# Two-layer diffusion transformer with modulated token mixers and gated feed-forward

A Trainium2 kernel in Tile, and a series of changes to it. Each change is traced through the code, then its result is given.

The kernel runs two transformer layers over 1024 image tokens, held as two chunks of 512, and 256 context tokens. Large matmuls split each fp32 operand into a high and a low part and add three products in one PSUM group, and `Seven` forms the image feed-forward from seven block products. ScalarE and VectorE, with GPSIMD for part of the work, make the splits, norms and gates, while DMAs issued mainly from the sync queue bring in weights and spill activations to DRAM. Buffers come from tagged pools whose slots pass from tile to tile in the order of first writes. The framework orders engines through the accesses to each tile, and part of layer 1 runs in a manually fixed order.

## The inputs

The reference program's inputs, by name, type and shape:

~~~text
x: float32 [1, 1024, 1024]
c: float32 [1, 1024]
ctx: float32 [1, 256, 1024]
c_ctx: float32 [1024]
ada_w: float32 [2, 1024, 6144]
ada_b: float32 [2, 6144]
norm_mix: float32 [2, 1024]
norm_ffn: float32 [2, 1024]
norm_final: float32 [1024]
ffn_in: float32 [2, 1024, 5632]
ffn_out: float32 [2, 2816, 1024]
ab_in: float32 [1, 1024, 1600]
ab_out: float32 [1, 1024, 1024]
mla_q_norm: float32 [1, 256]
mla_kv_norm: float32 [1, 256]
mla_wq_b: float32 [1, 256, 768]
mla_wkv_b: float32 [1, 256, 1024]
cmlp_v_norm: float32 [1, 512]
cmlp_ws: float32 [1, 4, 128, 128]
cmlp_bs: float32 [1, 4, 128]
cd_in: float32 [1, 1024, 2304]
cd_out: float32 [1, 1024, 1024]
ret_decay_fwd: float32 [1, 4]
ret_decay_bwd: float32 [1, 4]
ret_norm: float32 [1, 512]
swa_sink: float32 [1, 8]
~~~

## The kernel

This version passes the check below. Parts that the changes do not touch are left out, as marked.

~~~python
import math
from contextlib import ExitStack
import numpy as np
import concourse.bass as bass
import concourse.tile as tile
from concourse import mybir
from concourse.masks import make_identity
F32 = mybir.dt.float32
F32R = mybir.dt.float32r
BF16 = mybir.dt.bfloat16
AF = mybir.ActivationFunctionType
ALU = mybir.AluOpType
AX = mybir.AxisListType
PSUM = bass.MemoryType.PSUM
DRAM = bass.MemoryType.DRAM
P = 128
D = 1024
KB = D // P
SEQ = 1024
CTX = 256
HID = 2816
NJ = HID // P
EPS = 1e-6
NEG = -1e30
CH = [(0, 512), (512, 512), (1024, 256)]
MLA_SCALE = (128 + 64) ** -0.5
SWAP = [(i + 16) % 32 for i in range(32)]
SHIFT_M, SCALE_M, GATE_M, SHIFT_F, SCALE_F, GATE_F = range(6)
def f32(ap):
    return ap.bitcast(F32)
def dit(ctx, tc, A, out):
# ... lines 32 to 35 left out
    def pool(stack, name, bufs=1, space=None, side=None):
        kw = dict(name=name, bufs=bufs, reuse_waits="tile")
        if side is not None:
            kw["side"] = side
        if space is not None:
            kw["space"] = space
        if space == DRAM:
            kw.pop("reuse_waits")
        return stack.enter_context(tc.tile_pool(**kw))
    uid = [0]
    def T(p, shape, tag, dt=F32, bufs=None):
        uid[0] += 1
        kw = {} if bufs is None else dict(bufs=bufs)
        return p.tile(list(shape), dt, tag=tag, name=f"{tag}_{uid[0]}", **kw)
# ... lines 50 to 57 left out
    def t2k(tag="t2k"):
        tag = t2a.get(tag, tag)
        return T(t2p[0], [P, 512], tag, F32, t2n[tag])
    def t2_pool(stack, name, t2k=6, acc=3, rstd=2):
        t2p[0] = pool(stack, name)
        t2n.update(t2k=t2k, acc=acc, rstd=rstd)
        t2a.clear()
# ... lines 65 to 71 left out
    EPC = {n: eps[:, i : i + 1] for i, n in enumerate((1, 128, 256, 1024))}
    cols = T(cst, [P, A["cols"].shape[1]], "cols")
    sy.dma_start(cols, A["cols"])
    CO = COL_OFFSETS
# ... lines 76 to 78 left out
    def col(name, n):
        return cols[:, CO[name] : CO[name] + n]
    def split(hi, lo, src, heng="act", leng="dve"):
        if heng == "act":
            ac.activation(hi, src, AF.Identity)
# ... lines 84 to 87 left out
        else:
            po.tensor_tensor(lo, src, f32(hi), op=ALU.subtract)
    def mm3(ps, wh, wl, xh, xl, first, last, more=False):
        te.matmul(ps, wh, xh, start=first, stop=False, skip_group_check=more)
        te.matmul(ps, wl, xh, start=False, stop=False, skip_group_check=more)
        te.matmul(ps, wh, xl, start=False, stop=last, skip_group_check=more)
    cond = {}
    cond["x"] = T(pada, [P, D], "cond_x")
    WI = {"x": 0, "c": 1}
    mods = {}
    parts = {}
    def mod_tile(l, typ):
        if (l, typ) not in mods:
            mods[l, typ] = T(cst, [P, KB, 2], f"md_{l}{typ}")
        return mods[l, typ]
    def mod(l, w, typ, b):
        return mods[l, typ][:, b, WI[w] : WI[w] + 1]
    def ada_cols(l, typ, b0, b1):
        o = CO["ada_b"] + (l * 6 + typ) * KB
        return cols[:, o + b0 : o + b1].unsqueeze(2)
    def ada_scale(l, typ, s, b0, b1):
        if typ in (SCALE_M, SCALE_F):
            g = col("nmix" if typ == SCALE_M else "nffn", 16)[:, l * KB + b0 : l * KB + b1]
            ve.scalar_tensor_tensor(s, s, 1.0, g.unsqueeze(2).to_broadcast(list(s.shape)), op0=ALU.add, op1=ALU.mult)
# ... lines 112 to 132 left out
    mark = [None]
    def ada_bg(n):
        for _ in range(min(n, len(ada_pending))):
            ada_pending.pop(0)()
    def ada_queue(l, typ, whichs):
        for b in range(KB):
            ada_pending.append(lambda b=b: ada_block(l, typ, b, whichs))
        ada_pending.append(lambda: ada_finish(l, typ, len(whichs)))
    class Rms:
        def __init__(self, n, dim, total=0, late=0):
            self.n, self.e = n, EPC[dim]
            self.total = total
            self.ps = T(pp, [P, 512], "ps")[:, :n] if total and total == late else None
            self.acc = None
            self.count, self.early = 0, total - late if late else 99
            self.late = []
            self.summed = False
            self.eng = po
        def add(self, src):
            n = self.n
            self.count += 1
            if self.ps is not None:
                sq = t2k()
                self.last = ac.activation(sq[:, :n], src, AF.Square).ins
                te.matmul(self.ps, ones, sq[:, :n], start=self.count == 1, stop=self.count == self.total)
                return
            if self.acc is None:
                self.acc = t2k("acc")
                self.last = ac.activation(self.acc[:, :n], src, AF.Square).ins
                return
            sq = t2k()
            self.last = ac.activation(sq[:, :n], src, AF.Square).ins
            if self.count > self.early:
                self.late.append(sq)
            else:
                self.eng.tensor_tensor(self.acc[:, :n], sq[:, :n], self.acc[:, :n], op=ALU.add)
        def sums(self):
# ... lines 170 to 176 left out
            self.summed = True
        def finish(self, in_order=False):
            n = self.n
            if not self.summed:
                self.sums()
            ps = self.ps
            r0, t = t2k()[:, :n], t2k()[:, :n]
            with es() if in_order else tc.issue_after(self.last):
                pl = ac.preload_act_table_set("natural_log_exp_and_others").ins
            with es() if in_order else tc.issue_after(pl):
                ac.activation(r0, ps, AF.Ln, bias=self.e)
            ac.activation(r0, r0, AF.Exp, scale=-0.5)
            ac.activation(t, r0, AF.Square)
            ve.scalar_tensor_tensor(t, ps, self.e, t, op0=ALU.add, op1=ALU.mult)
            self.r = t2k("rstd")
            ve.scalar_tensor_tensor(self.r[:, :n], t, -3.0, r0, op0=ALU.add, op1=ALU.mult)
# ... lines 193 to 202 left out
    def act_tile(c, shape, dt=F32R):
        return T(act, shape, "a16" if CH[c][1] == 512 else "a8", dt, 4 if CH[c][1] == 512 else 2)
    def act_pair(c):
        n = CH[c][1]
        return act_tile(c, [P, 8, n]), act_tile(c, [P, 8, n])
    wpools = []
    wnext = [0]
    def dma_after(ins, dst, src):
        with tc.issue_after(ins):
            return sy.dma_start(dst, src).ins
    def load_w(src, leng="pool", after=None):
        wp, bufs, rb = wpools[wnext[0] % len(wpools)]
        wnext[0] += 1
        raw = T(wp, [P, 1024], "raw", bufs=rb)
        if after is None:
            mark[0] = sy.dma_start(raw, src).ins
        else:
            mark[0] = dma_after(after, raw, src)
        hi = T(wp, [P, 1024], "wh", F32R, bufs=bufs)
        lo = T(wp, [P, 1024], "wl", F32R, bufs=bufs)
        split(hi, lo, raw, "act", leng)
        return hi, lo
    def mmk(ps, w, xp, n, order):
        for i, k in enumerate(order):
            ks = slice(k * P, k * P + P)
            mm3(ps[:, :n], w[0][:, ks], w[1][:, ks], xp[0][:, k], xp[1][:, k], i == 0, i == KB - 1)
    deferred = []
    def run_deferred():
        if deferred:
            deferred.pop(0)()
    LATE = [4, 5, 6, 7, 0, 1, 2, 3]
    def mm_blk(w, c, xn, pop=True, order=range(KB)):
        while c not in xn:
            run_deferred()
        ps = T(pp, [P, 512], "ps")
        mmk(ps, w, xn[c], CH[c][1], order)
        if pop:
            run_deferred()
        return ps[:, : CH[c][1]]
    ocd = [T(dram, [P, 8, n], f"oc{c}") for c, (_, n) in enumerate(CH)]
    psA = es()
    pp = pool(psA, "psA", bufs=8, space=PSUM)
# ... lines 245 to 253 left out
    def load_cond(key, name):
        sy.dma_start(cond[key], A[name])
        ac.activation(cond[key], cond[key], AF.Silu)
# ... lines 257 to 271 left out
    MIX = (SCALE_M, SHIFT_M)
# ... lines 273 to 276 left out
    def ada_slot(typ, b):
        t, i = slots[2 * b + MIX.index(typ)]
        return t[:, i]
    def ada_dot(typ, b, which):
        jk = T(pada, [P, 1024], "junk", BF16)
        i = WI[which]
        ve.tensor_tensor_reduce(jk, ada_slot(typ, b), cond[which], op0=ALU.mult, op1=ALU.add, scale=1.0, scalar=0.0,
                                accum_out=mods[0, typ][:, b, i : i + 1])
    def ada_done(typ, which, b0, b1):
        i = WI[which]
        m_ = mods[0, typ][:, b0:b1, i : i + 1]
# ... lines 288 to 306 left out
    def norm_blk(c, b):
        w = "c" if c == 2 else "x"
        rm[c].apply(xs[c][:, b], mod(0, w, SCALE_M, b), mod(0, w, SHIFT_M, b), xn[c][0][:, b], xn[c][1][:, b])
# ... lines 310 to 375 left out
    def u_gelu(c, g):
        ac.activation(u[c][:, g], ups[c, g][:, : CH[c][1]], AF.Gelu_apprx_tanh)
# ... lines 378 to 389 left out
    G = [(0, range(0, 4)), (1, range(4, 8)), (2, range(8, 10))]
# ... lines 391 to 547 left out
    U = {}
# ... lines 549 to 580 left out
    def score(qc, h, s):
# ... lines 582 to 585 left out
        S = T(pps, [P, 1536], "S")
# ... lines 587 to 620 left out
    def pv(qc, h):
# ... lines 622 to 635 left out
        del U[qc, h]
    def load_act(c, srcd, order=range(8)):
        n = CH[c][1]
        hi, lo = act_pair(c)
        for b in order:
            raw = t2k()
            sy.dma_start(raw[:, :n], srcd[c][:, b])
            split(hi[:, b], lo[:, b], raw[:, :n])
        return hi, lo
# ... lines 645 to 674 left out
    sA.close()
    def cut(hi, lo, src, bias=None):
        b = 0.0 if bias is None else bias
        ac.activation(hi, src, AF.Identity, bias=b)
        if bias is None:
            ve.tensor_tensor(lo, src, f32(hi), op=ALU.subtract)
        else:
            ve.scalar_tensor_tensor(lo, src, b, f32(hi), op0=ALU.add, op1=ALU.subtract)
    def sub(o, a, b, c):
        ve.scalar_tensor_tensor(o, a, b, c, op0=ALU.add, op1=ALU.subtract)
        return o
    class Halves:
        def __init__(self, p_, *tags, bufs=None):
            self.h = [T(p_, [P, 4, 512], t, F32, (bufs or PXB)[t]) for t in tags]
# ... lines 689 to 694 left out
    PXB = dict(w1=2, rx=1, wo=1)
    def halves(pX):
        return Halves(pX, "w1", "rx"), Halves(pX, "w1", "wo")
    NP = NJ // 2
    NB = -(-NP // 2)
    HI = {n: i for i, n in enumerate(("B11", "B21", "T2", "T3", "T1", "T4", "B22"))}
    SI = {n: i for i, n in enumerate(("S2", "S4", "S3", "S1"))}
    PROD = [("A11", "B11", 0, True, 0, 0), ("A12", "B21", 1, True, 0, 0), ("S2", "T2", 0, False, 0, 4), ("S3", "T3", 1, True, 1, 4),
            ("S1", "T1", 0, False, 1, 4), ("A22", "T4", 1, False, 0, 4), ("S4", "B22", 0, False, 1, 0)]
    STEPS = [(i, b) for i in range(7) for b in range(NB)]
    class Seven:
        def __init__(self, l, xs_, pX, pT, lead):
            self.l, self.x, self.t, self.pX, self.pT, self.lead = l, xs_, {}, pX, pT, lead
            sh = mods[l, SHIFT_F]
            self.sh = [sh[:, k, 0:1] for k in range(KB)]
            d = T(cst, [P, 4, 1], f"dsh{l}")
            ve.tensor_tensor(d, sh[:, 4:8, 0:1], sh[:, 0:4, 0:1], op=ALU.subtract)
            self.d = [d[:, k] for k in range(4)]
            self.xr = [T(dram, [P, 8, 512], f"xr{l}{c}") for c in range(2)]
            self.hd = [T(dram, [P, 7, 2, 512], f"hd{l}{b}") for b in range(NB)]
            self.sd = [T(dram, [P, 4, 2, 512], f"sd{l}{b}") for b in range(NB)]
            self.W1, self.raws, self.pre, self.hid, self.wor, self.ready = {}, {}, {}, {}, {}, {}
            self.nraw, self.t2 = 0, {}
        def spill(self, c, m):
            sy.dma_start(self.xr[c][:, m], self.x[c][:, m])
        def t8(self, shape, dt=F32R):
            return T(self.pT, shape, "tx", dt, 4)
        def alloc(self, name):
# ... lines 723 to 728 left out
        def scaled(self, c, r, k):
            y = self.x[c][:, k]
            ve.scalar_tensor_tensor(y, y, mod(self.l, "x", SCALE_F, k), r.r, op0=ALU.mult, op1=ALU.mult)
        def parts(self, name, at, raws, bias=None):
# ... lines 733 to 747 left out
            todo()
        def first(self, r):
            for k in range(KB):
                self.scaled(0, r, k)
            self.parts("B11", None, lambda k: self.x[0][:, k], lambda k: self.sh[k])
            self.parts("B21", None, lambda k: self.x[0][:, k + 4], lambda k: self.sh[k + 4])
# ... lines 754 to 758 left out
        def t2_raw(self, k):
            self.t2[k] = t2k()
            return sub(self.t2[k], self.x[1][:, k + 4], self.sh[k + 4], self.x[0][:, k])
        def t4_raw(self, k):
            y = self.x[0][:, k + 4]
            return sub(y, y, self.sh[k + 4], self.t2[k])
        def t24_raw(self, k):
            self.t2_raw(k)
            self.t4_raw(k)
        def t3_raw(self, k):
            x1 = self.x[1]
            return sub(x1[:, k], x1[:, k + 4], self.d[k], x1[:, k])
        def second(self, r, at, which=("T2", "T3", "T1", "T4", "B22"), early=False):
            x0, x1, sh = self.x[0], self.x[1], self.sh
            def r2(k):
                self.t1_raw(r, k)
                return self.t2_raw(k)
            do = dict(T2=((lambda k: self.t2[k]) if early else r2,), T3=((lambda k: x1[:, k]) if early else self.t3_raw,), T1=(lambda k: x0[:, k],),
                      T4=((lambda k: x0[:, k + 4]) if early else self.t4_raw,),
                      B22=(lambda k: x1[:, k + 4], lambda k: sh[k + 4]))
            for n in which:
                self.parts(n, at, *do[n])
        def raw8(self, shape):
            i = self.nraw % 3
            self.nraw += 1
            return T(self.pX, shape, "rx", F32, 1) if i == 2 else T(self.pA, shape, "raw", F32, 2)
        def mm4(self, ps, w, wi, t, first, last):
            t = self.t[t]
            for k in range(4):
# ... lines 788 to 793 left out
        def load_fi(self, j):
            if j < NJ:
                self.raws[j] = self.load_into(self.raw8([P, 4, 512]), j)
# ... lines 797 to 805 left out
        def front_1(self, j):
            X = T(pp, [P, 512], "ps")
            self.mm4(X, self.W1[j], 0, "B11", True, True)
            self.pre[j] = [X]
        def front_2(self, j):
            Y = T(pp, [P, 512], "ps")
            self.mm4(Y, self.W1.pop(j), 1, "B21", True, True)
            self.pre[j].append(Y)
        def front_s(self, j):
            s1 = t2k("g0")
            ac.activation(s1, self.pre[j][0], AF.Identity)
            self.pre[j].append(s1)
        def front_3(self, j):
            X, Y, g = self.pre[j]
            ve.tensor_tensor(g, Y, g, op=ALU.add)
            ac.activation(g, g, AF.Silu)
            self.pre[j] = X, g
# ... lines 823 to 830 left out
        def hid_out(self, p, ts_):
            for n, t in ts_:
                sy.dma_start(self.hd[p // 2][:, HI[n], p % 2], t)
# ... lines 834 to 841 left out
        def wo_store(self, p):
            sy.dma_start(self.sd[p // 2][:, :, p % 2], self.wor.pop(p))
# ... lines 844 to 958 left out
    class Back:
        def __init__(self, sv, j, raw):
            self.sv, self.j, self.raw = sv, j, raw
        def comb(self, i, e=ve):
            o, a, b, op = [(3, 2, 3, ALU.add), (2, 0, 2, ALU.subtract), (0, 3, 0, ALU.subtract), (1, 1, 0, ALU.subtract)][i]
            r_ = self.raw
            e.tensor_tensor(r_[:, o : o + 1], r_[:, a : a + 1], r_[:, b : b + 1], op=op)
        def part2(self):
            w = T(self.sv.pA2, [P, 2, 1, 512], "w2", F32R, 2)
            cut(w[:, 0], w[:, 1], self.raw[:, 3:4])
            self.w2 = w[:, 0], w[:, 1]
        def part(self, n):
            w = T(self.sv.pA2, [P, 2, 2, 512], "w34", F32R, 3)
            a = 0 if n == 3 else 2
            cut(w[:, 0], w[:, 1], self.raw[:, a : a + 2])
            setattr(self, f"w{n}", (w[:, 0], w[:, 1]))
    class Block:
        def __init__(self, sv, j, w):
            self.sv, self.j, self.w = sv, j, w
            self.X, self.g0 = sv.pre.pop(j)
        def m6(self):
            self.sv.mm4(self.X, self.w.w3, 0, "T2", False, True)
        def u1(self):
            self.h0 = t2k()
            ac.activation(self.h0, self.X, AF.Identity)
        def m7(self):
            self.Z = T(pp, [P, 512], "ps")
            self.sv.mm4(self.Z, self.w.w4, 0, "T3", True, True)
        def z7(self):
            self.h1 = t2k()
            ac.activation(self.h1, self.Z, AF.Identity)
        def m5(self):
            self.sv.mm4(self.X, self.w.w4, 1, "T1", False, True)
        def c22(self):
            ve.tensor_tensor(self.h1, self.X, self.h1, op=ALU.add)
        def m4(self):
            self.sv.mm4(self.Z, self.w.w2, 0, "T4", False, True)
        def c21(self):
            ve.tensor_tensor(self.h0, self.Z, self.h0, op=ALU.add)
        def gate0(self):
            ve.tensor_tensor(self.h0, self.h0, self.g0, op=ALU.mult)
        def m3(self):
            self.sv.mm4(self.X, self.w.w3, 1, "B22", False, True)
        def gate1(self):
            g1 = t2k("g0")
# ... lines 1004 to 1006 left out
    def seven_pools(stack, l):
        p_ = t2p[0] = pool(stack, f"pA{l}")
        t2n.update(t2k=7, g0=6)
        t2a.update(rstd="g0", acc="g0")
        return p_
    sAda.close()
    psE = es()
    pp = pool(psE, "psE", bufs=8, space=PSUM)
    sX = es()
    pX = pool(sX, "pX0", side="right")
    sA = es()
    pA = seven_pools(sA, 0)
    sC = es()
    pada = pool(sC, "pada0")
    cond["x"] = T(pada, [P, D], "cond_x0")
    cond["c"] = T(pada, [P, D], "cond_c0")
    sT = es()
    pT = pool(sT, "pT0", side="right")
    sL = es()
    pwA = pool(sL, "pwA0")
    x = dict(enumerate(halves(pX)))
    x[2] = T(pA, [P, 8, CTX], "raw", F32, 2)
    def load_x_res(c):
        srcx = A["ctxT"] if c == 2 else A["xT"][c]
        for h in range(2):
            sy.dma_start(x[c][:, 4 * h : 4 * h + 4], srcx[:, 4 * h : 4 * h + 4])
    def which(c):
        return "c" if c == 2 else "x"
    class MixerOut:
        def __init__(self, l, wsrc, leng="pool"):
            self.l, self.wsrc, self.leng = l, wsrc, leng
            self.rm, self.xn, self.w = {}, {}, {}
        def load(self, m):
            self.w[m] = load_w(self.wsrc(m), self.leng)
        def block(self, m, c, acts):
            if c not in self.rm:
                self.rm[c] = Rms(CH[c][1], 1024)
            if m not in self.w:
                self.load(m)
            ps = mm_blk(self.w[m], c, acts, order=LATE)
            xm = x[c][:, m]
            ve.scalar_tensor_tensor(xm, ps, mod(self.l, which(c), GATE_M, m), xm, op0=ALU.mult, op1=ALU.add)
            self.rm[c].add(xm)
        def norm(self, c):
            norm_apply(self.xn, self.rm[c], x[c], c, self.l, SCALE_F, SHIFT_F)
        def sweep(self, cs, acts):
            for m in range(8):
                for c in cs:
                    self.block(m, c, acts)
            self.w = {}
    def norm_apply(xn, r, xc, c, l, sc, sh):
        def later():
            r.finish()
            pair = act_pair(c)
            for b in range(KB):
                r.apply(xc[:, b], mod(l, which(c), sc, b), mod(l, which(c), sh, b), pair[0][:, b], pair[1][:, b])
            xn[c] = pair
        deferred.append(later)
    mo = MixerOut(0, lambda m: A["w_abo"][m])
    mo.w.update(wpre)
    sv = Seven(0, x, pX, pT, 3)
    xc0 = T(dram, [P, 8, CTX], "xc0")
    dc0 = T(dram, [P, 8, CTX], "dc0")
    cw, chid = {}, {}
    def part8(t, src, raw):
        mark[0] = sy.dma_start(raw, src).ins
        cut(t[0], t[1], raw)
        return t
    def load8(src):
        t = sv.t8([P, 2, 1024])
        return part8((t[:, 0], t[:, 1]), src, T(pwA, [P, 1024], "raw", F32, 4))
    def load_m(m):
        mo.w[m] = load8(mo.wsrc(m % KB))
    for m in (2, 3):
        load_m(m)
    acts[2] = load_act(2, ocd, LATE)
    load_x_res(0)
    for m in (4, 5):
        load_m(m)
    load_x_res(2)
    for key, name in (("x", "c"), ("c", "c_ctx")):
        sy.dma_start(cond[key], A[name])
        ac.activation(cond[key], cond[key], AF.Silu)
    for m in range(KB):
        for c in (0, 2):
            mo.block(m, c, acts)
        sv.spill(0, m)
        if m > 1:
            load_m(m + 4)
        if m == 3:
            acts[1] = load_act(1, ocd, LATE)
        if m == 4:
            load_x_res(1)
    sy.dma_start(xc0, x[2])
    mo.w = {m - KB: w for m, w in mo.w.items() if m >= KB}
    def first0():
        mo.rm[0].finish()
        sv.first(mo.rm[0])
    deferred.append(first0)
    mo.norm(2)
    mo.rm[1] = Rms(512, 1024, KB, 2)
    for m in range(KB):
        mo.block(m, 1, acts)
        sv.spill(1, m)
        if m + 4 < KB:
            mo.w[m + 4] = load8(mo.wsrc(m + 4))
        if m in (5, 6):
            cw.setdefault(("fi", 0), []).append(load8(A["w_fi"][0, 0, m - 5]))
    mo.w = {}
    xn = mo.xn
    sL.close()
    sL = es()
    pC = pool(sL, "pC0")
    sv.pA = pA
    couts = [T(pp, [P, 512], "ps") for _ in range(4)]
    def ctx_load(j, what):
        if what == "fi":
            t = act_tile(0, [P, 2, 2, 1024])
            dst = [((t[:, 0, i], t[:, 1, i]), A["w_fi"][0, j, i]) for i in range(2)]
        else:
            t = sv.t8([P, 2, 1024])
            dst = [((t[:, 0], t[:, 1]), A["w_fo"][0, j])]
        cw[what, j] = [part8(d, src, T(pC, [P, 1024], "cr", F32, 3)) for d, src in dst]
    def ctx_in(j):
        ps = T(pp, [P, 512], "ps")
        for i, (hi, lo) in enumerate(cw.pop(("fi", j))):
            for k in range(KB):
                ks = slice(k * P, k * P + P)
                mm3(ps[:, i * CTX : i * CTX + CTX], hi[:, ks], lo[:, ks], xn[2][0][:, k], xn[2][1][:, k], k == 0, k == KB - 1)
        g = t2k()
        ac.activation(g[:, :CTX], ps[:, :CTX], AF.Silu)
        ve.tensor_tensor(g[:, :CTX], g[:, :CTX], ps[:, CTX:], op=ALU.mult)
        h = T(pC, [P, 2, CTX], "ch", F32R, 2)
        cut(h[:, 0], h[:, 1], g[:, :CTX])
        chid[j] = h
    def ctx_out(j):
        hi, lo = cw.pop(("fo", j))[0]
        h = chid.pop(j)
        for m in range(KB):
            ms = slice(m * P, m * P + P)
            ps = couts[m // 2][:, m % 2 * CTX : m % 2 * CTX + CTX]
            mm3(ps, hi[:, ms], lo[:, ms], h[:, 0], h[:, 1], j == 0 and m % 2 == 0, j == NJ - 1, True)
    while 2 not in xn:
        run_deferred()
    ctx_load(1, "fi")
    ada_queue(1, GATE_M, ["x"])
    for j in range(NJ):
        ctx_in(j)
        ctx_load(j, "fo")
        if j + 2 < NJ:
            ctx_load(j + 2, "fi")
        if j:
            ctx_out(j - 1)
        if j == 1:
            mo.rm[1].finish()
        if 2 <= j < 6:
            sv.t1_raw(mo.rm[1], j - 2)
            sv.t3_raw(j - 2)
        if 6 <= j < 10:
            sv.t24_raw(j - 6)
        ada_bg(1 + (j % 3 == 1))
        if j == 10:
            with tc.issue_after(mark[0]):
                sv.load_fi(0)
                sv.load_fi(1)
        if j == NJ - 4:
            sv.pre_w(0, T(pC, [P, 1024], "cr", F32, 3), sv.t8([P, 2, 2, 512]))
        if j >= NJ - 2:
            k = j - NJ + 3
            sv.pre_w(k, T(pC, [P, 1024], "cr", F32, 3), sv.t8([P, 2, 2, 512]))
    sv.second(None, None, ("T2",), True)
    ctx_out(NJ - 1)
    ada_bg(1000)
    sL.close()
    sC.close()
    sM = es()
# ... lines 1183 to 1187 left out
    pW = sv.pA2 = pool(sW, "pW0")
    bk = Back(sv, 0, sv.raws.pop(0))
    sv.second(None, None, ("T3",), True)
    bk.part2()
    for i in range(4):
        bk.comb(i)
    d = T(pW, [P, 8, CTX], "w34", F32, 3)
    for m in range(KB):
        ac.activation(d[:, m], couts[m // 2][:, m % 2 * CTX : m % 2 * CTX + CTX], AF.Identity, scale=mod(0, "c", GATE_F, m))
    sy.dma_start(dc0, d)
    sv.load_fi(2)
    sv.front_s(0)
    bk.part(4)
    bk.part(3)
    sv.front_3(0)
    bl = Block(sv, 0, bk)
    sv.front_s(1)
    sv.second(None, None, ("T1",), True)
    bl.m6()
    bl.m7()
    sv.front_3(1)
    sv.front_s(2)
    bl.u1()
    def at0(name, k):
        if (name, k) == ("T4", 0):
            bl.m5()
        if (name, k) == ("T4", 2):
# ... lines 1215 to 1218 left out
        if (name, k) == ("B22", 1):
            bl.c22()
    sv.second(None, at0, ("T4", "B22"), True)
    sv.load_fi(3)
    sv.main(bl)
# ... lines 1224 to 1228 left out
    for c in range(2):
        sy.dma_start(x[c], sv.xr[c])
    xd = [T(dram, [P, 8, 512], f"xd{c}") for c in range(2)]
    rm1, xn1 = {}, {}
    rm1[0] = Rms(512, 1024, KB, 2)
    rm1[1] = Rms(512, 1024, KB, 3)
    for c in range(2):
# ... lines 1236 to 1255 left out
    def cd_epi(kind, m):
        def epi(_, c, ps):
            o, n = CH[c]
            if kind == "sq":
                raw = sqT[:, m, o : o + n]
            else:
                raw = t2k()[:, :n]
            ac.activation(raw, ps, AF.Identity)
            while pend:
                pend.pop()()
            if kind not in ("sv", "rv", "rg") and c < 2:
                rope(raw, o, n)
            if kind in ("rk", "rq", "rv", "rg"):
                (ac if kind == "rg" else sy).dma_start(zd[kind][:, m, o : o + n], raw)
            elif kind == "sk":
                pend.append(lambda: sk_split(raw, o, n))
            elif kind == "sv":
                deferred.append(lambda: sv_tr(raw, o, n))
        return epi
    epis = [cd_epi(*w) for w in cdw]
    adc = T(pX, [P, 2, 1024], "wo", F32, 1)
    ada_tail = [(typ, b) for typ in (SCALE_F, SHIFT_F, GATE_F) for b in range(KB)]
    def ada_one(typ, b):
        w = T(pX, [P, 2, 1024], "w1", F32, 2)[:, 0]
        sy.dma_start(w.rearrange("p (h n) -> p h n", h=2), A["ada"][1, typ * KB + b].rearrange("h p n -> p h n"))
        m_ = mod_tile(1, typ)
        ve.tensor_tensor_reduce(adc[:, 1], w, adc[:, 0], op0=ALU.mult, op1=ALU.add, scale=1.0, scalar=0.0,
                                accum_out=m_[:, b, 0:1])
        if b == KB - 1:
            m_ = m_[:, :, 0:1]
            ve.tensor_tensor(m_, m_, ada_cols(1, typ, 0, KB), op=ALU.add)
            ada_scale(1, typ, m_, 0, KB)
    wt = {}
    def pre_cd(wi):
        raw = T(pX, [P, 1024], "wo", F32, 1)
        sy.dma_start(raw, A["w_cd"][wi])
        w = T(pX, [P, 2, 1024], "w1", F32R, 2)
        cut(w[:, 0], w[:, 1], raw)
        wt[wi] = w[:, 0], w[:, 1]
    def bg0(i, b):
        if (i, b) == (1, 0):
            t = [T(pX, [P, 8, CTX], "w1", F32, 2) for _ in range(2)]
            sy.dma_start(t[0], xc0)
            sy.dma_start(t[1], dc0)
            ve.tensor_tensor(t[0], t[0], t[1], op=ALU.add)
            r = rm1[2] = Rms(CTX, 1024)
            r.eng = ve
            for k in range(KB):
                r.add(t[0][:, k])
            x.append(t[0])
        if (i, b) == (2, 1):
            norm_apply(xn1, rm1[2], x[2], 2, 1, SCALE_M, SHIFT_M)
            run_deferred()
        if (i, b) == (2, 2):
            sy.dma_start(adc[:, 0], A["c"])
            ac.activation(adc[:, 0], adc[:, 0], AF.Silu)
        if (i, b) >= (2, 3):
            for _ in range(1 + (b == NB - 1)):
                if ada_tail:
                    ada_one(*ada_tail.pop(0))
        if i == 6 and b in (1, 3):
            pre_cd(10 + b // 2)
    def added0(i, c, m, s):
        if i in (1, 5):
            rm1[0].add(x[0][:, m])
        if i in (4, 6):
            rm1[1].add(x[1][:, m])
        if i in (5, 6) and m % 4 == 3:
            sy.dma_start(xd[c][:, m - 3 : m + 1], x[c][:, m - 3 : m + 1])
        if i in (1, 4) and m % 4 == 3:
            sy.dma_start(xd[c][:, m - 3 : m + 1], x[c][:, m - 3 : m + 1])
    def cd_blk(wi, c):
        epis[wi](0, c, mm_blk(wt[wi], c, xn1, False))
    def ended0(i, s):
        if i in (5, 6):
# ... lines 1331 to 1333 left out
            norm_apply(xn1, rm1[c], x[c], c, 1, SCALE_M, SHIFT_M)
            run_deferred()
    sv.out(x, [slice(0, 512)], added0, ended0, bg0)
    xn = xn1
    for wi, c in ((10, 0), (11, 2), (11, 0)):
        cd_blk(wi, c)
    t2p[0] = pT
    t2n["tx"] = 4
    t2a["t2k"] = "tx"
# ... lines 1343 to 1350 left out
    SC = 64 ** -0.5
# ... lines 1352 to 1412 left out
    qs2 = act_tile(2, [P, 2, 8, P])
    def piece(wi, c, load):
        def go():
            if load:
# ... lines 1417 to 1426 left out
    U = {}
# ... lines 1428 to 1437 left out
    def blocks(i):
        lo, hi = max(i - 1, 0), min(i + 1, 7)
        return lo, hi
    def swa_score(i, hp):
# ... lines 1442 to 1447 left out
        for e in range(2):
            h = hp * 2 + e
            S = T(pps, [P, 1024], "S")
# ... lines 1451 to 1503 left out
    V = {}
# ... lines 1505 to 1531 left out
    rq = act_tile(2, [P, 2, SEQ], F32)
    rkc = T(pJ, [P, 2, CTX], "rkc")
    retc = T(pJ, [P, 3 * P + 8], "retc")
    vtc = T(pJ, [P, 2, 512], "vtc")
    ST = act_tile(0, [P, 8, 4, P], F32)
    vtx = act_tile(0, [P, 8, 512], F32)
    vtok = [vtx[:, i] for i in range(8)] + [vtc[:, i] for i in range(2)]
    with tc.high_priority():
        sy.dma_start(retc, A["retc"])
        sy.dma_start(rkc, zd["rk"][:, :, SEQ:])
    def load_j():
        with tc.high_priority():
            sy.dma_start(rk, zd["rk"][:, :, :SEQ])
        sy.dma_start(rq, zd["rq"][:, :, :SEQ])
        sy.dma_start(sg[:, 0, :512], zd["rg"][:, 0, :512])
        sy.dma_start(sg[:, :, 512:], zd["rg"][:, :, 512:SEQ])
    def rg_piece(m):
        ac.activation(sg[:, m, :512], mm_blk(load_w(A["w_cd"][14 + m]), 0, xn), AF.Identity)
    dif, tqf, tqb, tk8 = retc[:, 0:P], retc[:, P : 2 * P], retc[:, 2 * P : 3 * P], retc[:, 3 * P :]
    KS = 64 ** -0.5
    kd8 = T(pJ, [P, 8], "kd8")
    ve.tensor_tensor(kd8, tk8, lg[:, 0:8], op=ALU.mult)
    ac.activation(kd8, kd8, AF.Exp)
    ve.tensor_scalar(kd8, kd8, KS, None, op0=ALU.mult)
    FW, BW = slice(0, 64), slice(64, P)
    Us, kds = {}, {}
    last_rv = [None]
    def st_a(tb):
        rv = T(pJ, [P, 4, P], "rvp", bufs=2)
        with tc.high_priority():
            last_rv[0] = sy.dma_start(rv, zd["rv"][:, :, tb * P : tb * P + P]).ins
        ps = T(pp, [P, 512], "ps")
        for m in range(2):
            src = rk[:, m, tb * P : tb * P + P] if tb < 8 else rkc[:, m, (tb - 8) * P : (tb - 7) * P]
            te.transpose(ps[:, m * P : m * P + P], src, ident)
        kd = T(pJ, [P, 4, 2, 64], "kd", bufs=4)
        kv_ = ps[:, :256].rearrange("p (h d) -> p h d", h=4)
        for f in range(2):
            ve.tensor_tensor(kd[:, :, f], kv_, kd8[:, 4 * f : 4 * f + 4].unsqueeze(2).to_broadcast([P, 4, 64]), op=ALU.mult)
        ps = T(pp, [P, 512], "ps")
        for m in range(4):
            te.transpose(ps[:, m * P : m * P + P], rv[:, m], ident)
        ac.activation(vtok[tb], ps, AF.Identity)
        kds[tb] = kd
    st_a(8)
    sg = T(pJ, [P, 4, SEQ], "sg")
    load_j()
    cdc = T(pJ, [P, 4], "cdc")
    ac.activation(cdc, lg[:, 12:16], AF.Exp, scale=128.0)
    qdf, qdb = T(pJ, [P, 2, P], "qdf"), T(pJ, [P, 2, P], "qdb")
    for hp in range(2):
        ac.activation(qdf[:, hp], tqf, AF.Exp, scale=lg[:, 8 + hp : 9 + hp])
        ac.activation(qdb[:, hp], tqb, AF.Exp, scale=lg[:, 10 + hp : 11 + hp])
    dm = T(pJ, [P, 4, P], "dm")
    dr = T(pJ, [P, 4, P], "dr")
    ve.tensor_scalar(dr[:, 0], dif, 0.0, None, op0=ALU.max)
    ve.tensor_scalar(dr[:, 1], dif, -1.0, 0.0, op0=ALU.mult, op1=ALU.max)
# ... lines 1589 to 1597 left out
    def st_b(tb):
        ps = T(pp, [P, 512], "ps")
        for h in range(4):
            te.matmul(ps[:, h * P : h * P + P], kds[tb][:, h].rearrange("p a d -> p (a d)"), vtok[tb][:, h * P : h * P + P],
                      start=True, stop=True)
        pv_ = ps.rearrange("p (h e) -> p h e", h=4)
        if tb >= 8:
            Us[tb] = T(pJ, [P, 4, P], "us", bufs=2)
            ac.activation(Us[tb], pv_, AF.Identity)
            return
        if tb < 7:
            ac.activation(ST[FW, tb + 1], pv_[FW], AF.Identity)
        if tb > 0:
            ac.activation(ST[BW, tb - 1], pv_[BW], AF.Identity)
    def scan(dst, prev, uu, half):
        for h in range(4):
            ve.scalar_tensor_tensor(dst[half, h], prev[half, h], cdc[half, h : h + 1], uu[half, h], op0=ALU.mult, op1=ALU.add)
    ats = {}
    dmv = dm.rearrange("p (a e) q -> p a e q", e=2)
    def att(c):
        tk = slice(c * P, c * P + P)
        at = T(pJ, [P, 512], "at", bufs=2)
        atv = at.rearrange("p (a e q) -> p a e q", a=2, e=2)
        pse = [T(pp, [P, 512], "ps") for _ in range(2)]
        for hp in range(2):
            for e, a in enumerate((FW, BW)):
                te.matmul(pse[e][:, hp * P : hp * P + P], rk[a, hp, tk], rq[a, hp, tk], start=True, stop=True)
        for e in range(2):
            ve.tensor_tensor(atv[:, :, e], pse[e][:, :256].rearrange("p (a q) -> p a q", a=2), dmv[:, :, e], op=ALU.mult)
        ats[c] = at
    tbo = [8, 0, 9, 7, 1, 6, 2, 5, 3, 4]
    for i, tb in enumerate(tbo):
        if i:
            st_a(tb)
            st_b(tbo[i - 1])
        if i in (0, 3, 6):
            rg_piece(1 + i // 3)
    st_b(tbo[-1])
    for h in range(4):
        dma_after(last_rv[0], x[0][:, 2 * h : 2 * h + 2], xd[0][:, 2 * h : 2 * h + 2])
    for h in range(2):
        ac.activation(sg[:, :, h * 512 : h * 512 + 512], sg[:, :, h * 512 : h * 512 + 512], AF.Silu)
    scan(ST[:, 0], Us[8], Us[9], FW)
    scan(ST[:, 7], Us[9], Us[8], BW)
    def fwd(c):
        scan(ST[:, c], ST[:, c - 1], ST[:, c], FW)
    def bwd(c):
        scan(ST[:, c], ST[:, c + 1], ST[:, c], BW)
# ... lines 1646 to 1649 left out
    scans = [lambda: bwd(2), lambda: fwd(4), lambda: bwd(1), lambda: fwd(5), lambda: bwd(0), lambda: fwd(6), lambda: fwd(7)]
    acts = {}
    def act_late(c):
        acts[c] = act_pair(c)
        for b in range(4, 8):
            raw = t2k()
            sy.dma_start(raw, ocd[c][:, b])
            split(acts[c][0][:, b], acts[c][1][:, b], raw, "act", "pool")
    act_late(0)
    mo = MixerOut(1, lambda m: A["w_cdo"][m], "dve")
    ys, rs = {}, {}
    def y_mm(c):
        tk = slice(c * P, c * P + P)
        qc_ = T(pJ, [P, 4, P], "qcat", bufs=2)
        qv = qc_.rearrange("p (a e) q -> p a e q", e=2)
        for e, a in enumerate((FW, BW)):
            ve.tensor_tensor(qv[FW, :, e], rq[a, :, tk], qdf[a], op=ALU.mult)
            po.tensor_tensor(qv[BW, :, e], rq[a, :, tk], qdb[a], op=ALU.mult)
        ps = T(pp, [P, 512], "ps")
        for h in range(4):
            hs = slice(h * P, h * P + P)
            te.matmul(ps[:, hs], vtok[c][:, hs], ats[c][:, hs], start=True, stop=False)
            te.matmul(ps[:, hs], ST[:, c, h], qc_[:, h], start=False, stop=True)
        y = T(pJ, [P, 512], "kd", bufs=4)
        ac.activation(y, ps, AF.Identity)
        ys[c] = y
    def y_sq(c):
        rs[c] = Rms(512, 128)
        rs[c].add(ys[c])
    def y_post(c):
        y, r = ys[c], rs[c]
        tk = slice(c * P, c * P + P)
        for h in range(4):
            hs = slice(h * P, h * P + P)
            ve.scalar_tensor_tensor(y[:, hs], y[:, hs], col("retn", 4)[:, h : h + 1], r.r[:, hs], op0=ALU.mult, op1=ALU.mult)
        yv = y.rearrange("p (h q) -> p h q", h=4)
        (po if c < 4 else ve).tensor_tensor(yv, yv, sg[:, :, tk], op=ALU.mult)
        o = slice((c % 4) * P, (c % 4) * P + P)
        hi, lo = acts[c // 4]
        split(hi[:, 0:4, o], lo[:, 0:4, o], yv)
    order = [3, 2, 1, 0, 4, 5, 6, 7]
    m = 0
    for i in range(8 + 3):
        if i == 0:
            att(order[0])
        if i < 7:
            att(order[i + 1])
        if i < 8:
            y_mm(order[i])
        for _ in range(2 if i < 2 else 1):
            if scans:
                scans.pop(0)()
        if i == 7:
            act_late(1)
        if 1 < i < 10:
            y_sq(order[i - 2])
        if i > 2:
            rs[order[i - 3]].finish()
            y_post(order[i - 3])
        if i > 6:
            mo.block(m, 0, acts)
            m += 1
    for m in range(m, KB):
        mo.block(m, 0, acts)
    mo.w = {}
    sJ.close()
    sT = es()
    pT = pool(sT, "pT", side="right")
    pwB = pool(sF, "pwB3")
    wpools[:] = [(pwA, 2, 1), (pwB, 2, 2)]
    wnext[0] = 0
    mo.leng = "dve"
    mo.load(0)
    for h in range(4):
        sy.dma_start(x[1][:, 2 * h : 2 * h + 2], xd[1][:, 2 * h : 2 * h + 2])
    mo.load(1)
    LEAD = 5
    sv = Seven(1, x, pX, pT, LEAD)
    for m in range(KB):
        sv.spill(0, m)
    def first():
        mo.rm[0].finish()
        sv.first(mo.rm[0])
    deferred.append(first)
    mo.rm[1] = Rms(512, 1024, KB, 2)
    mo.rm[1].eng = ve
    for m in range(KB):
        mo.block(m, 1, acts)
        sv.spill(1, m)
        if m < LEAD:
            sv.pre_w(m, T(pwB, [P, 1024], "fr", F32, 2), sv.t8([P, 2, 2, 512]) if m else act_tile(2, [P, 2, 2, 512]))
        if m == 0:
            bk = Back(sv, 0, sv.load_into(act_tile(2, [P, 4, 512], F32), 0))
    sM = es()
    sM.enter_context(tc.manual_schedule())
    sv.front_1(0)
    mo.rm[1].sums()
    for j in range(LEAD):
        if j:
            sv.front_1(j)
        sv.front_2(j)
    sF.close()
    sL.close()
    sA = es()
    sv.pA = sv.pA2 = seven_pools(sA, 1)
    sv.load_fi(1)
    sv.load_fi(2)
    sv.front_s(0)
    bk.part2()
    for i in range(4):
        bk.comb(i)
    mo.rm[1].finish(True)
    bk.part(4)
    bk.part(3)
    sv.front_3(0)
    bl = Block(sv, 0, bk)
    plan = {("T2", 0): [lambda: sv.front_s(1)], ("T2", 1): [lambda: sv.front_3(1), lambda: sv.front_s(2)],
            ("T2", 3): [lambda: sv.front_3(2), lambda: sv.front_s(3)], ("T3", 0): [lambda: sv.front_3(3), bl.m6],
            ("T3", 2): [lambda: sv.front_s(4)], ("T1", 0): [lambda: sv.front_3(4), bl.m7, bl.u1], ("T4", 0): [bl.m5],
            ("T4", 2): [bl.z7], ("B22", 0): [bl.m4], ("B22", 1): [bl.c22]}
    def at(name, k):
        for f_ in plan.get((name, k), ()):
            f_()
    sv.second(mo.rm[1], at)
    sv.load_fi(3)
    sv.main(bl)
    sM.close()
    rm1 = {0: Rms(512, 1024, KB, 3)}
    cuts = [slice(0, 256), slice(256, 512)]
    for c in range(2):
# ... lines 1780 to 1810 left out
COL_OFFSETS = {}
def layout(inp):
    f = lambda a: np.ascontiguousarray(np.asarray(a, dtype=np.float32))
    I = {k: np.asarray(v) for k, v in inp.items()}
# ... lines 1815 to 1819 left out
    def feat(w):
        k, m = w.shape
        return f(w.reshape(k // P, P, m).transpose(1, 0, 2))
    R = {}
# ... lines 1824 to 1874 left out
    tk8 = np.concatenate([np.tile((127 - p_)[:, None], (1, 4)), np.tile(p_[:, None], (1, 4))], 1)
    R["retc"] = f(np.concatenate([p_[None] - p_[:, None], np.tile(p_[None] + 1, (P, 1)), np.tile(128 - p_[None], (P, 1)), tk8], 1))
# ... lines 1877 to 1888 left out
    R["ropeC"] = f(np.tile(cs[:, fi].T, (2, 1)))
    R["ropeS"] = f(np.tile((sn[:, fi] * sg).T, (2, 1)))
    return R
def kernel(**inputs):
# ... lines 1893 to 1896 left out
    aps = {
        n: nc.dram_tensor(f"in_{n}_dram", a.shape, mybir.dt.from_np(a.dtype), kind="ExternalInput").ap()
        for n, a in arrays.items()
    }
    out = nc.dram_tensor("out_dram", (2, P, KB, 512), F32, kind="ExternalOutput").ap()
# ... lines 1902 to 1908 left out
~~~

## The check

Each version is built for the chip and then run in the instruction-level simulator with its race detector on. The run must end, and the outputs must be finite and agree with the reference within bounds. A version can fail by a data race (a PSUM bank conflict among them), a semaphore race, a deadlock, NaN or inf, wrong values, a read of memory that it has not written, or a refusal by the build. The simulator fills memory that was never written with NaN and refuses most reads of bytes that still belong to an earlier tile. Tile gives a tile its slot at its first write; tiles of one tag take their slots in the order in which the code first writes them, while other ready work may be reordered; a deadlock over slots is found when the kernel is built.

## Change 1, to the kernel above

This one passes the check and is taken as given; a later change starts from it.

~~~diff
--- before.py
+++ after.py
@@ -210,10 +210,14 @@
     def dma_after(ins, dst, src):
         with tc.issue_after(ins):
             return sy.dma_start(dst, src).ins
+    halves_ = [None, 0]
+    def raw_half():
+        halves_[1] ^= 1
+        return halves_[0][:, halves_[1]]
     def load_w(src, leng="pool", after=None):
         wp, bufs, rb = wpools[wnext[0] % len(wpools)]
         wnext[0] += 1
-        raw = T(wp, [P, 1024], "raw", bufs=rb)
+        raw = T(wp, [P, 1024], "raw", bufs=rb) if rb else raw_half()
         if after is None:
             mark[0] = sy.dma_start(raw, src).ins
         else:
@@ -1020,10 +1024,9 @@
     pada = pool(sC, "pada0")
     cond["x"] = T(pada, [P, D], "cond_x0")
     cond["c"] = T(pada, [P, D], "cond_c0")
-    sT = es()
-    pT = pool(sT, "pT0", side="right")
     sL = es()
     pwA = pool(sL, "pwA0")
+    wpools[:] = [(pwA, 4, 2)]
     x = dict(enumerate(halves(pX)))
     x[2] = T(pA, [P, 8, CTX], "raw", F32, 2)
     def load_x_res(c):
@@ -1064,54 +1067,62 @@
         deferred.append(later)
     mo = MixerOut(0, lambda m: A["w_abo"][m])
     mo.w.update(wpre)
-    sv = Seven(0, x, pX, pT, 3)
-    xc0 = T(dram, [P, 8, CTX], "xc0")
-    dc0 = T(dram, [P, 8, CTX], "dc0")
-    cw, chid = {}, {}
-    def part8(t, src, raw):
-        mark[0] = sy.dma_start(raw, src).ins
-        cut(t[0], t[1], raw)
-        return t
-    def load8(src):
-        t = sv.t8([P, 2, 1024])
-        return part8((t[:, 0], t[:, 1]), src, T(pwA, [P, 1024], "raw", F32, 4))
-    def load_m(m):
-        mo.w[m] = load8(mo.wsrc(m % KB))
     for m in (2, 3):
-        load_m(m)
-    acts[2] = load_act(2, ocd, LATE)
+        mo.load(m)
     load_x_res(0)
+    acts[2] = load_act(2, ocd)
     for m in (4, 5):
-        load_m(m)
+        mo.load(m)
     load_x_res(2)
     for key, name in (("x", "c"), ("c", "c_ctx")):
         sy.dma_start(cond[key], A[name])
         ac.activation(cond[key], cond[key], AF.Silu)
+    sv = Seven(0, x, pX, None, 3)
+    xc0 = T(dram, [P, 8, CTX], "xc0")
+    dc0 = T(dram, [P, 8, CTX], "dc0")
     for m in range(KB):
-        for c in (0, 2):
-            mo.block(m, c, acts)
+        mo.block(m, 0, acts)
+        if m + 2 < KB:
+            for m_ in (m + 2, m + 3):
+                if m_ < KB and m_ not in mo.w:
+                    mo.load(m_)
+        if m == 4:
+            acts[1] = load_act(1, ocd)
+    mo.w = {m: load_w(mo.wsrc(m), "dve") for m in range(2)}
+    load_x_res(1)
+    for m in range(KB):
         sv.spill(0, m)
-        if m > 1:
-            load_m(m + 4)
-        if m == 3:
-            acts[1] = load_act(1, ocd, LATE)
-        if m == 4:
-            load_x_res(1)
-    sy.dma_start(xc0, x[2])
-    mo.w = {m - KB: w for m, w in mo.w.items() if m >= KB}
     def first0():
         mo.rm[0].finish()
         sv.first(mo.rm[0])
     deferred.append(first0)
+    for m in range(KB):
+        mo.block(m, 2, acts)
+        ada_bg(m % 2)
+    sL.close()
+    sT = es()
+    pT = sv.pT = pool(sT, "pT0", side="right")
+    sL = es()
+    pwB = pool(sL, "pwB0")
+    wpools[:] = [(pwB, 2, 0)]
+    halves_[0] = T(pA, [P, 2, 1024], "raw", F32, 2)
+    mo.w = {m: load_w(mo.wsrc(m), "dve") for m in range(2)}
+    sy.dma_start(xc0, x[2])
     mo.norm(2)
     mo.rm[1] = Rms(512, 1024, KB, 2)
+    cw, chid = {}, {}
+    def ctx_part(dst, src, raw):
+        mark[0] = sy.dma_start(raw, src).ins
+        cut(dst[0], dst[1], raw)
+        return dst
     for m in range(KB):
         mo.block(m, 1, acts)
         sv.spill(1, m)
-        if m + 4 < KB:
-            mo.w[m + 4] = load8(mo.wsrc(m + 4))
+        ada_bg(1)
         if m in (5, 6):
-            cw.setdefault(("fi", 0), []).append(load8(A["w_fi"][0, 0, m - 5]))
+            t = sv.t8([P, 2, 1024])
+            cw.setdefault(("fi", 0), []).append(
+                ctx_part((t[:, 0], t[:, 1]), A["w_fi"][0, 0, m - 5], raw_half()))
     mo.w = {}
     xn = mo.xn
     sL.close()
@@ -1126,7 +1137,7 @@
         else:
             t = sv.t8([P, 2, 1024])
             dst = [((t[:, 0], t[:, 1]), A["w_fo"][0, j])]
-        cw[what, j] = [part8(d, src, T(pC, [P, 1024], "cr", F32, 3)) for d, src in dst]
+        cw[what, j] = [ctx_part(d, src, T(pC, [P, 1024], "cr", F32, 3)) for d, src in dst]
     def ctx_in(j):
         ps = T(pp, [P, 512], "ps")
         for i, (hi, lo) in enumerate(cw.pop(("fi", j))):
@@ -1149,7 +1160,9 @@
     while 2 not in xn:
         run_deferred()
     ctx_load(1, "fi")
-    ada_queue(1, GATE_M, ["x"])
+    ada_bg(1000)
+    for typ in (GATE_M, SCALE_F, GATE_F):
+        ada_queue(1, typ, ["x"])
     for j in range(NJ):
         ctx_in(j)
         ctx_load(j, "fo")
@@ -1164,7 +1177,7 @@
             sv.t3_raw(j - 2)
         if 6 <= j < 10:
             sv.t24_raw(j - 6)
-        ada_bg(1 + (j % 3 == 1))
+        ada_bg(1 + (j % 4 == 1))
         if j == 10:
             with tc.issue_after(mark[0]):
                 sv.load_fi(0)
@@ -1197,11 +1210,11 @@
     sy.dma_start(dc0, d)
     sv.load_fi(2)
     sv.front_s(0)
-    bk.part(4)
     bk.part(3)
     sv.front_3(0)
     bl = Block(sv, 0, bk)
     sv.front_s(1)
+    bk.part(4)
     sv.second(None, None, ("T1",), True)
     bl.m6()
     bl.m7()
@@ -1274,7 +1287,7 @@
         return epi
     epis = [cd_epi(*w) for w in cdw]
     adc = T(pX, [P, 2, 1024], "wo", F32, 1)
-    ada_tail = [(typ, b) for typ in (SCALE_F, SHIFT_F, GATE_F) for b in range(KB)]
+    ada_tail = [(SHIFT_F, b) for b in range(KB)]
     def ada_one(typ, b):
         w = T(pX, [P, 2, 1024], "w1", F32, 2)[:, 0]
         sy.dma_start(w.rearrange("p (h n) -> p h n", h=2), A["ada"][1, typ * KB + b].rearrange("h p n -> p h n"))
@@ -1306,13 +1319,11 @@
         if (i, b) == (2, 1):
             norm_apply(xn1, rm1[2], x[2], 2, 1, SCALE_M, SHIFT_M)
             run_deferred()
-        if (i, b) == (2, 2):
+        if (i, b) == (2, 3):
             sy.dma_start(adc[:, 0], A["c"])
             ac.activation(adc[:, 0], adc[:, 0], AF.Silu)
-        if (i, b) >= (2, 3):
-            for _ in range(1 + (b == NB - 1)):
-                if ada_tail:
-                    ada_one(*ada_tail.pop(0))
+        if (i, b) > (2, 3) and b % 2 and ada_tail:
+            ada_one(*ada_tail.pop(0))
         if i == 6 and b in (1, 3):
             pre_cd(10 + b // 2)
     def added0(i, c, m, s):
@@ -1759,8 +1770,8 @@
     for i in range(4):
         bk.comb(i)
     mo.rm[1].finish(True)
+    bk.part(3)
     bk.part(4)
-    bk.part(3)
     sv.front_3(0)
     bl = Block(sv, 0, bk)
     plan = {("T2", 0): [lambda: sv.front_s(1)], ("T2", 1): [lambda: sv.front_3(1), lambda: sv.front_s(2)],
~~~

## Change 2, on top of change 1

~~~diff
--- before.py
+++ after.py
@@ -1319,11 +1319,13 @@
         if (i, b) == (2, 1):
             norm_apply(xn1, rm1[2], x[2], 2, 1, SCALE_M, SHIFT_M)
             run_deferred()
-        if (i, b) == (2, 3):
+        if (i, b) == (2, 2):
             sy.dma_start(adc[:, 0], A["c"])
             ac.activation(adc[:, 0], adc[:, 0], AF.Silu)
-        if (i, b) > (2, 3) and b % 2 and ada_tail:
-            ada_one(*ada_tail.pop(0))
+        if (i, b) >= (2, 3):
+            for _ in range(1 + (b == NB - 1)):
+                if ada_tail:
+                    ada_one(*ada_tail.pop(0))
         if i == 6 and b in (1, 3):
             pre_cd(10 + b // 2)
     def added0(i, c, m, s):
@@ -1770,8 +1772,8 @@
     for i in range(4):
         bk.comb(i)
     mo.rm[1].finish(True)
+    bk.part(4)
     bk.part(3)
-    bk.part(4)
     sv.front_3(0)
     bl = Block(sv, 0, bk)
     plan = {("T2", 0): [lambda: sv.front_s(1)], ("T2", 1): [lambda: sv.front_3(1), lambda: sv.front_s(2)],
~~~

The change loads `adc` one step earlier, issues the `ada_tail` blocks at every step from (2, 3), and puts `bk.part(4)` before `bk.part(3)` in layer 1. Two things are to be checked: whether the `wo` and `w1` slots used by `adc` and `ada_one` are free of their other owners when taken, and whether the `w34` tiles get slots in the manually scheduled order without a circular wait.

In `pX`, `wo` has one slot and `w1` two. At (1, 0) `t[0]` and `t[1]` take `w1`; `t[1]` is read there, and `t[0]` up to the norm run at (2, 1). `adc` is now written at (2, 2). `NB` is 6 and `ada_tail` holds eight blocks: one each at (2, 3) and (2, 4), two at (2, 5), one each at (3, 0) to (3, 3). Each `w` tile is released by its own reduce, which needs only that tile and `adc`, and the eighth reduce is the last reader of `adc`. `pre_cd` takes both tags at (6, 1) and (6, 3), so those slots are given up earlier in the code.

`seven_pools(sA, 1)` opens a new pool for `sv.pA2`, with three `w34` slots. `bk.part(4)` and `bk.part(3)` take two of them and wait for no other `w34` tile. Both only read `raw`, after all four `bk.comb(i)`, and both `w3` and `w4` are set before `Block(sv, 0, bk)`. Their cuts wait only on instructions earlier in the manual order, so no circle forms. The slot that a fourth `w34` tile needs comes free with `bl.m5`, the last printed reader of `w4`, which `plan` places ahead of `sv.main(bl)`.

Verdict: it passes the check.

Result: the version passed the check.

## Change 3, to the kernel above

~~~diff
--- before.py
+++ after.py
@@ -1091,8 +1091,7 @@
         for c in (0, 2):
             mo.block(m, c, acts)
         sv.spill(0, m)
-        if m > 1:
-            load_m(m + 4)
+        load_m(m + 5)
         if m == 3:
             acts[1] = load_act(1, ocd, LATE)
         if m == 4:
~~~

The change makes the first mixer sweep call `load_m(m + 5)` in every iteration, instead of `load_m(m + 4)` from the third iteration on. Two things are to be checked: whether each `tx` slot that a load takes is released by work that does not wait for that load, and whether `mo.w` holds the right weights for every block, including blocks loaded twice.

`t8` gives `tx` four slots, and the loads of 2, 3, 4 and 5 ahead of the sweep fill them. At `m` = 0 `load_m(5)` rebinds `mo.w[5]`, so the first block-5 tile has no matmul reader and is free once its own `cut` is done; the second takes that slot. The loads of 6 to 11 then wait for blocks 2 to 7, and the load of 12 for `mo.block(0, 1, acts)`, the reader of tile 8.

Each of those blocks stands one iteration after the load that waits for it, yet none reads the waiting tile. The waiting `cut` is not ready, ready work may pass it, and the block's matmuls release the slot. The four `raw` slots drain through the same cuts in the same order, so no circle closes.

`load_m` fetches `mo.wsrc(m % KB)`, so both loads of 5 hold the same weights. Keys 8 to 12 become 0 to 4 with weights 0 to 4. The second sweep reloads 4 at `m` = 0 with equal contents, and the unread tile 12 is free after its `cut`. Every block finds its own weights.

Verdict: it passes the check.

Result: the version passed the check.

## Change 4, to the kernel above

~~~diff
--- before.py
+++ after.py
@@ -1630,7 +1630,7 @@
         if i:
             st_a(tb)
             st_b(tbo[i - 1])
-        if i in (0, 3, 6):
+        if i in (3, 6):
             rg_piece(1 + i // 3)
     st_b(tbo[-1])
     for h in range(4):
~~~

The change drops the `rg_piece` call at `i == 0` of the `tbo` loop and keeps those at 3 and 6. Two things are to be checked: whether every part of `sg` that the `AF.Silu` activations read has been written by `load_j` or `rg_piece`, and whether later `load_w` calls find their slots with `wnext` one step lower.

`sg` is `[P, 4, SEQ]`, four rows of 1024 columns. `load_j` writes `sg[:, 0, :512]` and `sg[:, :, 512:]`, which leaves the first 512 columns of rows 1, 2 and 3. `rg_piece(m)` writes `sg[:, m, :512]`. With `i in (3, 6)`, `1 + i // 3` takes only the values 2 and 3, so nothing writes `sg[:, 1, :512]`: 512 fp32 values, 2 KiB in every partition.

After `st_b(tbo[-1])` the first `AF.Silu` activation, at `h` = 0, reads `sg[:, :, 0:512]`, row 1 included. Those bytes of `sg` have had no write since an earlier tile held the memory, so the read is refused there. A chip would be harmed as well: stale gate values would pass through `y_post` into `acts`.

The counter `wnext` only chooses which entry of `wpools` serves a load, and each caller uses the tiles that its own `load_w` returned. One step lower it changes no weights, and `wnext[0] = 0` resets it later. The failure comes from the missing row alone.

Verdict: it reads memory that it has not written, or goes out of bounds.

Result: the version read memory that it had not written, or went out of bounds.

~~~text
RuntimeError: Attempt to read data for sbuf tensor sg_2518_16349 (id: 1872) accessed memory that's potentially conflicting with
  - sqT_1967_13109 (line 49, 
~~~
